# A change to a kernel

A Trainium2 kernel in raw Bass. Each change is traced through the code before it is run; then its result is given, and at the end why.

## The inputs

From the reference program:

~~~python
D_MODEL = 1024
BATCH = 1
SEQ = 256
DEPTH = 1
NORM_EPS = 1e-5
ATT_HEAD_DIM = 128
ATT_HEADS_PER_GROUP = 4
DILATED_GROUPS = ((128, 1), (512, 4), (2048, 16))
N_ATT_GROUPS = len(DILATED_GROUPS)
N_ATT_HEADS = N_ATT_GROUPS * ATT_HEADS_PER_GROUP
ATT_OUT_WIDTH = ATT_HEADS_PER_GROUP * ATT_HEAD_DIM
REL_BUCKETS = 32
REL_MAX_DIST = 2048
RET_HEADS = 4
RET_DK = 128
RET_DV = 256
RET_CHUNK = 128
ROPE_BASE = 10000.0
PROJ_SPLITS = (
    N_ATT_HEADS * ATT_HEAD_DIM, N_ATT_HEADS * ATT_HEAD_DIM, N_ATT_HEADS * ATT_HEAD_DIM,
    RET_HEADS * RET_DK, RET_HEADS * RET_DK,
    RET_HEADS * RET_DV, RET_HEADS * RET_DV,
    D_MODEL, D_MODEL,
)
PROJ_WIDTH = sum(PROJ_SPLITS)
PROJ_OFFSETS = tuple(int(v) for v in np.cumsum(PROJ_SPLITS)[:-1])
N_EXPERTS = 32
TOP_K = 4
D_EXPERT = 1024
SWIGLU_LIMIT = 7.0
SWIGLU_ALPHA = 1.702
MOE_BLOCK = 256
kernel_name = "hybrid_dilated_retention_moe_block"
_drawn_inputs = setup_inputs
def setup_inputs(seed: int = 0) -> dict:
    key = jax.random.key(seed)
    ks = jax.random.split(key, 16)
    D = D_MODEL
    nrm = jax.random.normal
    ret_w = RET_HEADS * RET_DV
    return {
        "x": nrm(ks[0], (BATCH, SEQ, D), jnp.float32),
        "norm_mix_g": 1.0 + 0.02 * nrm(ks[1], (DEPTH, D), jnp.float32),
        "w_in": nrm(ks[2], (DEPTH, D, PROJ_WIDTH), jnp.float32) * D ** -0.5,
        "rel_bias": 0.5 * nrm(ks[3], (REL_BUCKETS, N_ATT_HEADS), jnp.float32),
        "w_att_branch": nrm(ks[4], (DEPTH, ATT_OUT_WIDTH, D), jnp.float32) * ATT_OUT_WIDTH ** -0.5,
        "w_ret_branch": nrm(ks[5], (DEPTH, ret_w, D), jnp.float32) * ret_w ** -0.5,
        "w_out": nrm(ks[6], (DEPTH, D, D), jnp.float32) * D ** -0.5,
        "norm_ffn_g": 1.0 + 0.02 * nrm(ks[7], (DEPTH, D), jnp.float32),
        "w_router": nrm(ks[8], (DEPTH, D, N_EXPERTS), jnp.float32) * D ** -0.5,
        "b_router": 0.01 * nrm(ks[9], (DEPTH, N_EXPERTS), jnp.float32),
        "w1": nrm(ks[10], (DEPTH, N_EXPERTS, D, 2 * D_EXPERT), jnp.float32) * D ** -0.5,
        "b1": 0.01 * nrm(ks[11], (DEPTH, N_EXPERTS, 2 * D_EXPERT), jnp.float32),
        "w2": nrm(ks[12], (DEPTH, N_EXPERTS, D_EXPERT, D), jnp.float32) * D_EXPERT ** -0.5,
        "b2": 0.01 * nrm(ks[13], (DEPTH, N_EXPERTS, D), jnp.float32),
        "norm_final_g": 1.0 + 0.02 * nrm(ks[14], (D,), jnp.float32),
    }
def setup_inputs(seed=0):
    import zlib
    import numpy as np
    out = dict(_drawn_inputs(seed))
    spreads = {}
    factors = {'b1': 8.0, 'b2': 8.0, 'norm_final_g': 2.874}
    for name, (base, spread) in spreads.items():
        noise = np.random.default_rng([zlib.crc32(name.encode()), seed]).standard_normal(out[name].shape)
        drawn = base * np.exp(spread * noise) if base else spread * noise
        out[name] = jnp.asarray(drawn.astype(out[name].dtype))
    for name, factor in factors.items():
        out[name] = (out[name] * factor).astype(out[name].dtype)
    return out
~~~

## The kernel

This version passes the check below. Parts that the changes do not touch are left out, as marked.

~~~python
from contextlib import ExitStack
import numpy as np
import concourse.bass as bass
from concourse import mybir
ALU = mybir.AluOpType
ACT = mybir.ActivationFunctionType
AX = mybir.AxisListType
F32 = mybir.dt.float32
F32R = mybir.dt.float32r
BF16 = mybir.dt.bfloat16
I32 = mybir.dt.int32
U32 = mybir.dt.uint32
P = 128
D = 1024
T = 256
KC = D // P
TT = T // P
EPS = 1e-5
HALF = 512
# ... lines 20 to 27 left out
DV = 256
N_EXP = 32
TOP_K = 4
F = 1024
CAP = 64
# ... lines 33 to 57 left out
def host_constants():
# ... lines 59 to 73 left out
    before = (p[:, None] < p[None, :]).astype(f)
# ... lines 75 to 86 left out
    for g, (window, dilation) in enumerate(WINDOWS):
# ... lines 88 to 93 left out
def hybrid_block_kernel(nc, x_in, g_mix, w_in, rel_bias, w_att, w_ret, w_out, g_ffn, w_router, b_router,
                        w1, b1, w2, b2, g_final, c_early, c_lasting, c_decay, c_onehot, c_mask, c_item,
                        c_expert, out):
    with ExitStack() as ctx:
        def sb(name, shape, dt=F32):
            return ctx.enter_context(nc.sbuf_tensor(name, shape, dt))
        def sem(name):
            return ctx.enter_context(nc.semaphore(name))
        ps = ctx.enter_context(nc.psum_tensor("ps", [P, 8, HALF], F32))
        psf = ps[:, :, :].rearrange("p b n -> p (b n)")
        def bank(b, n=1):
            return psf[:, b * HALF:(b + n) * HALF]
        w1_ring = sb("w1_ring", [P, KC, 2 * F])
        w1_ring_end = nc.sbuf_base
        w2_ring = sb("w2_ring", [P, FQ, D])
        w1_flat = w1_ring[:, :, :].rearrange("p k n -> p (k n)")
        w2_flat = w2_ring[:, :, :].rearrange("p k n -> p (k n)")
        win = [w1_flat[:, b * KC * HALF:(b + 1) * KC * HALF].rearrange("p (k n) -> p k n", k=KC)
               for b in range(W_BUFS)]
        w_parts = nc.alloc_sbuf_tensor_at("w_parts", [P, UNITS, 2, 2, HALF], F32R, offset=w1_ring_end - 4 * UNITS * 4 * HALF)
        A_QK = sb("A_QK", [P, 8192 + 2048])
        retT_hi = nc.alloc_sbuf_tensor_at("retT_hi", [P, KC, T], F32R, offset=nc.sbuf_base - 4 * 10240 + 4 * 4096)
        behind_watt = nc.alloc_sbuf_tensor_at("behind_watt", [P, UNIT_WORDS], F32, offset=nc.sbuf_base - 4 * 2048)
# ... lines 117 to 125 stand in the diff
        xb = sb("xb", [P, TT, D])
        hT_lo = nc.alloc_sbuf_tensor_at("hT_lo", [P, KC, T], F32R, offset=nc.sbuf_base - 4 * TT * D)
        behind_xb = nc.alloc_sbuf_tensor_at("behind_xb", [P, UNIT_WORDS], F32, offset=nc.sbuf_base - 4 * UNIT_WORDS)
        gain = sb("gain", [P, D])
        attT_lo = nc.alloc_sbuf_tensor_at("attT_lo", [P, SLOTS, T], F32R, offset=nc.sbuf_base - 4 * D)
        lasting = sb("lasting", [P, 5 * P])
        before_bf = sb("before_bf", [P, P], BF16)
        ones_bf = sb("ones_bf", [P, P], BF16)
        wr_sb = sb("wr_sb", [P, KC, N_EXP])
        br_sb = sb("br_sb", [P, N_EXP])
        item_sb = sb("item_sb", [1, P])
        expert_sb = sb("expert_sb", [P, N_EXP])
        g_col = sb("g_col", [P, KC])
        g_rows = sb("g_rows", [KC, P])
        small = sb("small", [P, 192])
        bias_sb = sb("bias_sb", [P, 2 * F + D], BF16)
# ... lines 142 to 151 left out
        vA = A_W[:, 0:3072].rearrange("p (t n) -> p t n", t=TT)
        vR = A_W[:, 3072:5120].rearrange("p (t n) -> p t n", t=TT)
        wout = A_W[:, 0:8192].rearrange("p (k n) -> p k n", k=KC)
        rel_sb = A_W[0:REL_BUCKETS, 7168:7168 + N_ATT_HEADS]
        onehot_sb = A_W[0:REL_BUCKETS, 7200:7584]
        mask_sb = A_W[0:N_ATT_HEADS, 7584:7968]
# ... lines 158 to 162 left out
        st = w2_flat[:, 6400:7936].rearrange("p (h i) -> p h i", h=RH)
        rtmp = w2_flat[:, 4096:5120]
        merged = gr[:, :, :].rearrange("p a n -> p (a n)").rearrange("p (h t n) -> p h t n", h=2, t=TT)
        wret = w2_flat.rearrange("p (k n) -> p k n", k=KC)
        xT = [A_W[:, 5120 - 1024 * t:6144 - 1024 * t].rearrange("p (k q) -> p k q", k=KC) for t in range(TT)]
# ... lines 168 to 183 stand in the diff
        gexp = top[:, 96:104].rearrange("p (t j) -> p t j", t=TT)
        gden = top[:, 104:106]
        lowest = top[:, 106:108].rearrange("p (t j) -> p t j", t=TT)
        sel1 = A_W[:, 0:CAP // 2].bitcast(BF16)
        sel2 = A_W[:, CAP // 2:CAP].bitcast(BF16)
        sc_w = A_W[:, 256:256 + T]
# ... lines 190 to 199 stand in the diff
        scratch = nc.dram_tensor("bias_scratch", (N_ATT_HEADS, 384), F32, kind="Internal").ap()
        ssq, rstd = small[:, 0:2], small[:, 2:4]
        negmax = small[:, 8:16]
        denom = small[:, 16:24]
        rden = small[:, 24:32]
# ... lines 205 to 280 left out
        s_x2 = sem("residual_ready")
# ... lines 282 to 284 left out
        s_res = sem("residual_in_psum")
        s_lsq = sem("last_squares_summed")
        s_xt = sem("x_transposed")
        s_xte = sem("x_transposed_stored")
        s_lg = sem("logits_done")
# ... lines 290 to 296 stand in the diff
        s_bias = sem("bias_parts_rounded")
        s_rest_b = sem("bias_rests_ready")
        s_fin = sem("final_ready")
# ... lines 300 to 308 stand in the diff
            def __init__(self, name):
                self.w1_used = sem(f"{name}_w1_used")
                self.w2_used = sem(f"{name}_w2_used")
                self.sel1 = sem(f"{name}_first_bias_row_chosen")
                self.sel2 = sem(f"{name}_second_bias_row_chosen")
                self.slots = sem(f"{name}_slots_ready")
                self.wslots = sem(f"{name}_gated_slots_ready")
                self.gathered = sem(f"{name}_gathered")
# ... lines 317 to 326 left out
        main, extra = Steps("main"), Steps("extra")
# ... lines 328 to 369 left out
        HALVES = [(t, h, slice(h * HALF, (h + 1) * HALF)) for t in range(TT) for h in range(2)]
# ... lines 371 to 373 left out
        def branch_views(r):
            h, n = divmod(r, UNITS + 2)
            cols = slice(h * HALF, (h + 1) * HALF)
# ... lines 377 to 383 left out
        def _(sp):
# ... lines 385 to 398 left out
            for g in range(1, 17):
# ... lines 400 to 406 left out
                if g == 2:
                    for part in range(3):
                        rows = slice(part * N_EXP, (part + 1) * N_EXP)
                        sp.dma_start(bias_f[rows, 0:2 * F], b1).then_inc(s_bload, 16)
                        sp.dma_start(bias_f[rows, 2 * F:2 * F + D], b2).then_inc(s_bload, 16)
# ... lines 412 to 428 left out
            sp.dma_start(wout[:, 5:8, :], w_out[5 * P:D, :].rearrange("(k p) n -> p k n", p=P)).then_inc(s_woutb, 16)
# ... lines 430 to 486 left out
            for n, (t, h, cols) in enumerate(HALVES):
                sp.wait_ge(s_fin, n + 1)
                sp.dma_start(out[t * P:(t + 1) * P, cols], xb[:, t, cols]).then_inc(s_out, 16)
            sp.wait_ge(s_out, 16 * 2 * TT)
        @block.gpsimd
        def _(pool):
# ... lines 493 to 498 left out
            for c in range(3):
                cols = slice(c * D, (c + 1) * D)
                if c:
                    pool.wait_ge(s_bias, 4 * c)
                pool.tensor_copy(bias[:, cols], bias_f[:, cols]).then_inc(s_bias, 1)
                for part in (1, 2):
                    rows = slice(part * N_EXP, (part + 1) * N_EXP)
                    pool.wait_ge(s_bias, 4 * c + part)
                    pool.tensor_tensor(bias_f[rows, cols], bias_f[rows, cols], bias[rows, cols], ALU.subtract)\
                        .then_inc(s_rest_b, 1)
                    pool.wait_ge(s_rest_b, 3 * c + part)
                    pool.tensor_copy(bias[rows, cols], bias_f[rows, cols]).then_inc(s_bias, 1)
                rows = slice(2 * N_EXP, 3 * N_EXP)
                pool.wait_ge(s_bias, 4 * c + 3)
                pool.tensor_tensor(bias_f[rows, cols], bias_f[rows, cols], bias[rows, cols], ALU.subtract)\
                    .then_inc(s_rest_b, 1)
                pool.wait_ge(s_rest_b, 3 * c + 3)
                pool.tensor_copy(bias[rows, cols], bias_f[rows, cols]).then_inc(s_bias, 1)
            pool.wait_ge(s_bias, 12)
            pool.wait_ge(s_gain, 16)
            def gain_residual(t):
                for h in range(2):
                    pool.wait_ge(s_x2, 2 * t + h + 1)
# ... lines 522 to 540 stand in the diff
            def store_projection(g):
                b = 2 * (g % 2)
                act.wait_ge(s_wu, UNITS * (g + 1))
                if g < GROUPS:
                    act.activation(turned(A_QK[:, g * 1024:(g + 1) * 1024]), rows_of(bank(b, 2)), ACT.Copy)\
                        .then_inc(s_proje, 1)
                elif g < 8:
                    act.activation(A_QK[:, g * 1024:(g + 1) * 1024], bank(b, 2), ACT.Copy).then_inc(s_proje, 1)
                elif g < 11:
                    act.activation(vA[:, :, (g - 8) * HALF:(g - 7) * HALF], ps[:, b:b + 2, :], ACT.Copy).then_inc(s_proje, 1)
                elif g < 13:
                    act.activation(vR[:, :, (g - 11) * HALF:(g - 10) * HALF], ps[:, b:b + 2, :], ACT.Copy).then_inc(s_proje, 1)
                elif g < 15:
                    act.activation(gr[:, :, (g - 13) * HALF:(g - 12) * HALF], ps[:, b:b + 2, :], ACT.Silu).then_inc(s_proje, 1)
                else:
                    to = (gateA, gateR)[(g - 15) // 2][:, :, (g - 15) % 2 * HALF:((g - 15) % 2 + 1) * HALF]
                    act.activation(to, ps[:, b:b + 2, :], ACT.Sigmoid).then_inc(s_proje, 1)
            def high(u):
# ... lines 559 to 565 left out
                act.activation(hi, raw, ACT.Copy).then_inc(s_wh, 1)
# ... lines 567 to 581 left out
            act.activation(rstd, rstd, ACT.Sqrt).then_inc(s_root, 1)
            def high_tokens(b):
                act.wait_ge(s_ht, b + 1)
                act.wait_ge(s_gcol, 1)
                for c in range(2 * b, 2 * b + 2):
                    last = act.activation(hT_hi[:, c, :], ps[:, 4 + b, (c % 2) * T:(c % 2 + 1) * T], ACT.Copy,
                                          scale=gmix_col[:, c:c + 1])
                last.then_inc(s_hte, 1)
# ... lines 590 to 592 left out
            act.activation(xn[:, 1, HALF:D], xb[:, 1, HALF:D], ACT.Copy, scale=rstd[:, 1:2]).then_inc(s_ha, 1)
# ... lines 594 to 603 left out
            act.dma_start(br_sb[:, :], bass.AP(b_router.tensor, 0, [[0, P], [1, N_EXP]])).then_inc(s_small, 16)
            act.dma_start(item_sb[:, :], c_item).then_inc(s_small, 16)
            act.dma_start(expert_sb[:, :], c_expert).then_inc(s_small, 16)
# ... lines 607 to 624 left out
            def store_pt(s):
                for g in range(GROUPS):
# ... lines 627 to 629 left out
                    act.activation(ptb[:, s % 2, g, :], ps[:, 4 + g, 0:384], ACT.Copy).then_inc(s_pte, 1)
# ... lines 631 to 651 left out
            def high_branch(r):
# ... lines 653 to 655 left out
                act.activation(hi, raw, ACT.Copy).then_inc(s_wh, 1)
            def high_out(k):
# ... lines 658 to 660 left out
                act.activation(hi, raw, ACT.Copy).then_inc(s_wh, 1)
            def merged_high(j):
                act.wait_ge(s_mt, j + 1)
                act.activation(mergedT_hi[:, 2 * j:2 * j + 2, :].rearrange("p c t -> p (c t)"), bank(j % 2), ACT.Copy)\
# ... lines 665 to 673 left out
            act.dma_start(gain[:, :], bass.AP(g_ffn.tensor, 0, [[0, P], [1, D]])).then_inc(s_gain, 16)
# ... lines 675 to 680 left out
            for k in range(UNITS, KC):
                high_out(k)
            def square(n):
                t, h, cols = HALVES[n]
                act.wait_ge(s_x2, n + 1)
                if n:
                    act.wait_ge(s_x2sq, n)
                act.activation(squares, x2[:, t, cols], ACT.Square, accum_out=ssq2[:, n:n + 1])\
                    .then_inc(s_x2sq, 1)
            def high_part(n):
# ... lines 691 to 705 stand in the diff
            act.activation(warm, warm, ACT.Sqrt)
            square(0)
            square(1)
            root(0)
            high_part(0)
            high_part(1)
            for h in range(2):
                act.wait_ge(s_xt, h + 1)
                act.activation(xT[0][:, 4 * h:4 * h + 4, :].rearrange("p k q -> p (k q)"), bank(h), ACT.Copy)\
# ... lines 715 to 735 stand in the diff
            act.dma_start(gain[:, :], bass.AP(g_final.tensor, 0, [[0, P], [1, D]])).then_inc(s_gain, 16)
            def store_x(s, i):
                act.wait_ge(s.gathered, i + 1)
                act.activation(XT.rearrange("p k s -> p (k s)"), bank(2), ACT.Copy).then_inc(s.x, 1)
            def sigmoid(s, i):
                act.wait_ge(s.g, i + 1)
                act.activation(sg, gl, ACT.Sigmoid, scale=ALPHA).then_inc(s.sig, 1)
            def store_act(s, i):
                act.wait_ge(s.at, i + 1)
                act.activation(actT, bank(2), ACT.Copy).then_inc(s.ate, 1)
# ... lines 746 to 759 left out
            with act.If(n > 0):
# ... lines 761 to 765 left out
                act.activation(unused, eps_col, ACT.Copy)
            act.activation(warm, warm, ACT.Sqrt)
            for t in range(TT):
                act.wait_ge(*((s_scattered, N_EXP + 1) if t else (s_first, 1)))
                act.activation(junk, bank(4 + 2 * t, 2), ACT.Square, accum_out=ssum[:, t:t + 1]).then_inc(s_lsq, 1)
                act.wait_ge(s_lsq, t + 1)
                act.activation(ssum[:, t:t + 1], ssum[:, t:t + 1], ACT.Sqrt, bias=eps_col, scale=1.0 / D)\
                    .then_inc(s_lroot, 1)
        @block.tensor
        def _(pe):
# ... lines 776 to 789 left out
            pe.transpose(ps[:, 3, 0:KC], g_rows[:, :], ident[0:KC, 0:KC]).then_inc(s_gt, 1)
# ... lines 791 to 800 left out
            def project(g):
# ... lines 802 to 804 left out
                for u in range(UNITS):
                    pe.wait_ge(s_wl, UNITS * g + u + 1)
                    for kk in range(2):
                        k = 2 * u + kk
                        first, last = k == 0, k == KC - 1
                        hi, lo = w_parts[:, u, 0, kk, :], w_parts[:, u, 1, kk, :]
                        if g < 8:
                            for c in range(4):
                                o = ps[:, b + c // 2, (c % 2) * T:(c % 2 + 1) * T]
                                wh, wl = hi[:, c * P:(c + 1) * P], lo[:, c * P:(c + 1) * P]
                                pe.matmul(o, wh, hT_hi[:, k, :], start=first and c % 2 == 0, stop=False,
                                          skip_group_check=True)
# ... lines 817 to 825 left out
            def project_first():
                def products(u, w, tokens, opens, closes):
                    for kk in range(2):
                        k = 2 * u + kk
                        for c in range(4):
                            o = ps[:, c // 2, (c % 2) * T:(c % 2 + 1) * T]
                            mm = pe.matmul(o, w[:, kk, c * P:(c + 1) * P], tokens[:, k, :],
                                           start=opens and k == 0 and c % 2 == 0, stop=closes and k == KC - 1,
                                           skip_group_check=True)
# ... lines 835 to 991 left out
            def logits(t, ks):
                for k in ks:
                    mm = pe.matmul(ps[:, t, 0:N_EXP], xT[t][:, k, :], wr_sb[:, k, :],
                                   start=(k == 0), stop=(k == KC - 1))
                return mm
            def fill(b, count):
                for _ in range(count):
                    pe.matmul(ps[:, b, P:2 * P], ones_bf[:, :], ones_bf[:, :], start=True, stop=True)
# ... lines 1000 to 1011 left out
            for t in range(TT):
                for k in range(UNITS, KC):
# ... lines 1014 to 1018 left out
                        transpose_x2(0)
                mm.then_inc(s_wo, 1)
            pe.wait_ge(s_wr, KC)
            pe.wait_ge(s_bf, 1)
            pe.wait_ge(s_xte, 2)
# ... lines 1024 to 1034 stand in the diff
            pe.matmul(ps[:, 3, 64:96], ones_bf[:, :], mask_bf[:, 0, :], start=True, stop=False)
            pe.matmul(ps[:, 3, 64:96], ones_bf[:, :], mask_bf[:, 1, :], start=False, stop=True).then_inc(s_pos, 1)
# ... lines 1037 to 1056 stand in the diff
                for j in range(W1_ROWS):
                    k = u * W1_ROWS + j
                    for c in range(4):
                        o = ps[CAP * (c % 2):CAP * (c % 2) + CAP, c // 2, :]
                        mm = pe.matmul(o, XT[:, k, :], tile[:, j, c * HALF:(c + 1) * HALF],
                                       start=(k == 0), stop=(k == KC - 1))
                return mm
            def hidden_bias(s, i):
                pe.wait_ge(s.sel1, i + 1)
                for c in range(4):
                    o = ps[CAP * (c % 2):CAP * (c % 2) + CAP, c // 2, :]
                    pe.matmul(o, sel1[0:BIAS_ROWS, :], bias[:, c * HALF:(c + 1) * HALF], start=False, stop=False)
# ... lines 1069 to 1083 left out
            def transpose_act(s, i):
                pe.wait_ge(s.act, i + 1)
                for j in range(4):
                    mm = pe.transpose(ps[:, 2, j * P:(j + 1) * P], act_sb[:, j * P:(j + 1) * P], ident)
# ... lines 1088 to 1161 left out
            pe.wait_ge(s_res, TT)
# ... lines 1163 to 1192 left out
        def _(dve):
            chain = [0]
            def link(ins):
                chain[0] += 1
                ins.then_inc(s_dve, 1)
                dve.wait_ge(s_dve, chain[0])
            def root_mean_square():
                dve.wait_ge(s_sq, TT)
                dve.tensor_scalar(rstd, ssq, 1.0 / D, EPS, ALU.mult, ALU.add).then_inc(s_ms, 1)
                dve.wait_ge(s_root, 1)
                link(dve.reciprocal(rstd, rstd))
            def low(u):
                raw, hi, lo = unit_views(u)
                dve.wait_ge(s_wh, u + 1)
                dve.tensor_tensor(lo, raw, hi.bitcast(F32), ALU.subtract).then_inc(s_wl, 1)
# ... lines 1208 to 1210 left out
            def low_tokens(b):
                dve.wait_ge(s_hte, b + 1)
                for c in range(2 * b, 2 * b + 2):
                    last = dve.scalar_tensor_tensor(hT_lo[:, c, :], ps[:, 4 + b, (c % 2) * T:(c % 2 + 1) * T],
                                                    gmix_col[:, c:c + 1], hT_hi[:, c, :].bitcast(F32),
                                                    ALU.mult, ALU.subtract)
                last.then_inc(s_htl, 1)
            for b in range(2):
                for t in range(TT):
                    last = scale_tokens(t, slice(2 * b * P, 2 * (b + 1) * P))
                last.then_inc(s_h, 1)
                if b == 0:
                    dve.wait_ge(s_gt, 1)
                    dve.tensor_copy(gmix_col, ps[:, 3, 0:KC]).then_inc(s_gcol, 1)
            scale_tokens(0, slice(HALF, D)).then_inc(s_h, 1)
# ... lines 1226 to 1236 left out
            dve.tensor_tensor(tab_sb, ps[0:N_ATT_HEADS, 7, 0:384], mask_sb, ALU.add).then_inc(s_tabd, 1)
# ... lines 1238 to 1246 left out
            for i in range(2):
# ... lines 1248 to 1252 left out
                dve.tensor_tensor(qk[:, 6 + i, :, :], qk[:, 6 + i, :, :], rt4, ALU.add).then_inc(s_rotd, 1)
# ... lines 1254 to 1272 left out
            def softmax_scales(s):
                dve.wait_ge(s_exp, 2 * s + 2)
                link(dve.reciprocal(rden[:, 2 * s:2 * s + 2], denom[:, 2 * s:2 * s + 2]))
                for t, keys in enumerate((slice(0, P), slice(P, 384))):
                    dve.tensor_scalar(probs[:, s % 2, :, keys], probs[:, s % 2, :, keys],
                                      rden[:, 2 * s + t:2 * s + t + 1], None, ALU.mult).then_inc(s_norm, 1)
            def store_att(s):
# ... lines 1280 to 1282 left out
                dve.tensor_tensor(attT_lo[:, s, :], turned(ps[:, 7, 0:T]), rows_of(attT_hi[:, s, :].bitcast(F32)),
                                  ALU.subtract).then_inc(s_pvl, 1)
# ... lines 1285 to 1294 left out
            for h in range(RH):
                dve.wait_ge(s_rs, h + 1)
                dve.tensor_tensor(st[:, h, 0:T], ps[:, 4 + h, 0:T], decay[:, h, :], ALU.mult)
                dve.tensor_tensor(st[:, h, T:384], ps[:, 4 + h, T:384], decay[:, h, 0:P], ALU.mult).then_inc(s_rse, 1)
# ... lines 1299 to 1303 left out
            for t in range(TT):
                dve.wait_ge(s_ro, t + 1)
                for h in range(RH):
                    last = dve.bn_stats(bns[:, 4 * t + h, :], ret_head(t, h))
            link(last)
            for n in range(8):
                last = dve.bn_aggr(mv[:, n, :], bns[:, n, :])
            link(last)
            dve.tensor_scalar(rrstd, mv[:, :, 1], EPS, None, ALU.add).then_inc(s_rv, 1)
# ... lines 1313 to 1317 left out
            for t in range(TT):
                for h in range(RH):
                    n = 4 * t + h
                    last = dve.tensor_scalar(gr[:, t, h * DV:(h + 1) * DV], gr[:, t, h * DV:(h + 1) * DV],
                                             rrstd[:, n:n + 1], None, ALU.mult)
                link(last)
                for h in range(RH):
                    n = 4 * t + h
                    last = dve.scalar_tensor_tensor(gr[:, t, h * DV:(h + 1) * DV], ret_head(t, h), mv[:, n, 0:1],
                                                    gr[:, t, h * DV:(h + 1) * DV], ALU.subtract, ALU.mult)
                last.then_inc(s_rg, 1)
# ... lines 1329 to 1333 left out
            for k in range(KC):
                dve.tensor_scalar(wr_sb[:, k, :], wr_sb[:, k, :], g_col[:, k:k + 1], None, ALU.mult).then_inc(s_wr, 1)
            def low_branch(r):
                raw, hi, lo = branch_views(r)
                dve.wait_ge(s_wh, LAST_UNIT + r + 1)
                dve.tensor_tensor(lo, raw, hi.bitcast(F32), ALU.subtract).then_inc(s_wl, 1)
            def low_out(k):
                raw, hi, lo = wout_views(k)
                dve.wait_ge(s_wh, LAST_BRANCH + k + 1)
                dve.tensor_tensor(lo, raw, hi.bitcast(F32), ALU.subtract).then_inc(s_wl, 1)
            def gate_att(h, b):
                cols = slice(h * HALF, (h + 1) * HALF)
                dve.wait_ge(s_proje, 17)
                dve.wait_ge(s_wu, BRANCH_DONE[2 * h])
                dve.tensor_tensor(gateA[:, :, cols], gateA[:, :, cols], ps[:, b:b + TT, :], ALU.mult).then_inc(s_atg, 1)
            def merge(h, b):
                cols = slice(h * HALF, (h + 1) * HALF)
# ... lines 1351 to 1354 left out
                dve.tensor_tensor(merged[:, h], gateA[:, :, cols], gateR[:, :, cols], ALU.add).then_inc(s_mg, 1)
            def merged_low(j):
                dve.wait_ge(s_mt, 2 * (j // 2) + 2)
                dve.wait_ge(s_mh, j + 1)
                dve.tensor_tensor(mergedT_lo[:, 2 * j:2 * j + 2, :].rearrange("p c t -> p (c t)"), bank(j % 2),
                                  mergedT_hi[:, 2 * j:2 * j + 2, :].rearrange("p c t -> p (c t)").bitcast(F32),
                                  ALU.subtract).then_inc(s_ml, 1)
            for b in range(4):
                dve.wait_ge(s_rte, b + 1)
                dve.tensor_tensor(retT_lo[:, 2 * b:2 * b + 2, :].rearrange("p c t -> p (c t)"), bank(4 + b),
                                  retT_hi[:, 2 * b:2 * b + 2, :].rearrange("p c t -> p (c t)").bitcast(F32),
                                  ALU.subtract).then_inc(s_rtl, 1)
# ... lines 1367 to 1385 left out
            for k in range(UNITS, KC):
                low_out(k)
            def residual(t):
                dve.wait_ge(s_x[t], 32)
                dve.wait_ge(s_wo, t + 1)
                for h in range(2):
                    cols = slice(h * HALF, (h + 1) * HALF)
                    dve.tensor_tensor(in_unit_rows(x2[:, t, cols]), by_unit_row(xb[:, t, cols]),
                                      by_unit_row(bank(4 + 2 * t + h)), ALU.add).then_inc(s_x2, 1)
            def residual_scale(t):
                dve.wait_ge(s_x2sq, 2 * t + 2)
                dve.tensor_scalar(rstd[:, t:t + 1], ssq2[:, 2 * t:2 * t + 1], ssq2[:, 2 * t + 1:2 * t + 2], D * EPS, ALU.add,
                                  ALU.add).then_inc(s_ms2, 1)
# ... lines 1399 to 1443 stand in the diff
                    last = dve.tensor_scalar(s_one[:, t, :], slot_ids[:, 0:CAP], posm[:, t, bass.ds(col, 1)], None,
                                             ALU.is_equal)
                last.then_inc(s.slots, 1)
            def choose_bias(tile, done, col):
# ... lines 1448 to 1453 stand in the diff
            for b in range(1, 4):
                last = dve.tensor_scalar(posm[:, :, b * N_EXP:(b + 1) * N_EXP], posm[:, :, 3 * N_EXP:], -1.0 - b * CAP,
                                         None, ALU.add)
            link(last)
            dve.wait_ge(s_tke, TT)
            link(dve.reciprocal(gden, gden))
            for t in range(TT):
                last = dve.tensor_scalar(gexp[:, t, :], gexp[:, t, :], gden[:, t:t + 1], None, ALU.mult)
            link(last)
            shares = gexp.rearrange("p t (j a) -> p t j a", a=1).broadcast_to([P, TT, TOP_K, N_EXP])
            link(dve.tensor_tensor(weighed, chosen, shares, ALU.mult))
            link(dve.tensor_reduce(gates[:, :, 0:N_EXP], weighed.rearrange("p t j e -> p t e j"), AX.X, ALU.add))
# ... lines 1466 to 1468 left out
            for b in range(4):
                last = dve.tensor_scalar(keys[:, b * N_EXP:(b + 1) * N_EXP], lists[0:1, 96:128],
                                         float(b * CAP) if b else 1.0e9, None, ALU.is_gt)
            link(last)
            link(dve.tensor_reduce(lists[0:1, 64:65], keys, AX.X, ALU.add))
            link(dve.tensor_copy(list_i[0:1, 0:1], lists[0:1, 64:65]))
            link(dve.tensor_tensor(keys, keys, item_sb[:, :], ALU.mult))
            link(dve.max(lists[0:1, 64:72], keys))
            link(dve.match_replace(keys, lists[0:1, 64:72], keys, 0.0))
            link(dve.max(lists[0:1, 72:80], keys))
            link(dve.tensor_scalar(lists[0:1, 64:80], lists[0:1, 64:80], -1.0, float(P), ALU.mult, ALU.add))
            link(dve.tensor_scalar(lists[0:1, 64:80], lists[0:1, 64:80], float(P - 1), None, ALU.min))
            dve.tensor_copy(list_i[0:1, 16:32], lists[0:1, 64:80])
            for b in range(1, 4):
                last = dve.tensor_scalar(lists[0:1, 80:96] if b == 1 else lists[0:1, 96 + 16 * (b - 2):112 + 16 * (b - 2)],
                                         lists[0:1, 64:80], float(b * N_EXP), -float(N_EXP), ALU.is_ge, ALU.mult)
            link(last)
            for b in range(3):
                link(dve.tensor_tensor(lists[0:1, 64:80], lists[0:1, 64:80], lists[0:1, 80 + 16 * b:96 + 16 * b], ALU.add))
            dve.tensor_copy(list_i[0:1, 32:48], lists[0:1, 64:80]).then_inc(s_table, 1)
            dve.wait_ge(s_table, 1)
            def gated_slots(s, i, col):
                for t in range(TT):
                    last = dve.tensor_scalar(s_w[:, t, :], slot_ids, posm[:, t, bass.ds(col, 1)],
                                             gates[:, t, bass.ds(col, 1)], ALU.is_equal, ALU.mult)
                last.then_inc(s.wslots, 1)
# ... lines 1495 to 1498 left out
            def activate(s, i):
                dve.tensor_scalar(gl, bank(0), LIMIT, None, ALU.min).then_inc(s.g, 1)
                dve.tensor_scalar(ul, bank(1), LIMIT, -LIMIT, ALU.min, ALU.max).then_inc(s.chain, 1)
                dve.wait_ge(s.chain, i * 2 + 1)
                dve.wait_ge(s.g, i + 1)
                dve.scalar_tensor_tensor(ul, ul, 1.0, gl, ALU.add, ALU.mult).then_inc(s.chain, 1)
                dve.wait_ge(s.chain, i * 2 + 2)
                dve.wait_ge(s.sig, i + 1)
                dve.tensor_tensor(act_sb.rearrange("s (j p) -> s j p", j=W2_ROWS),
                                  ul.rearrange("s (p j) -> s j p", j=W2_ROWS),
                                  sg.rearrange("s (p j) -> s j p", j=W2_ROWS), ALU.mult).then_inc(s.act, 1)
            def store_y(s, i):
                dve.tensor_copy(y_sb, bank(3)).then_inc(s.ye, 1)
            def store_scatter(s, i):
                dve.wait_ge(s.sw, i + 1)
                dve.tensor_copy(sc_w, ps[:, 2, 0:T]).then_inc(s.swe, 1)
# ... lines 1515 to 1520 stand in the diff
            slots(main, 2, 2)
            with dve.Fori(0, N_EXP - 2) as i:
                gated_slots(main, i, i)
                hidden_done(i + 1)
                activate(main, i + 1)
                choose_bias(sel1, main.sel1, i + 2)
                dve.wait_ge(main.gathered, i + 3)
# ... lines 1528 to 1562 left out
            for n, (t, h, cols) in enumerate(HALVES):
# ... lines 1564 to 1566 left out
                dve.scalar_tensor_tensor(xb[:, t, cols], bank(4 + 2 * t + h), ssum[:, t:t + 1], gain[:, cols],
                                         ALU.mult, ALU.mult).then_inc(s_fin, 1)
# ... lines 1569 to 1591 left out
~~~

## The check

Each version is built for the chip and then run in the instruction-level simulator with its race detector on. The run must end, and the outputs must be finite and agree with the reference within bounds. A version can fail by a data race, a semaphore race, a deadlock, NaN or inf, wrong values, a read of memory that it has not written, or a refusal by the build. The simulator fills memory that was never written with NaN and refuses most reads of bytes that still belong to an earlier tile.

## Change 1, to the kernel above

~~~diff
--- before.py
+++ after.py
@@ -117,9 +117,11 @@
         retT_lo = sb("retT_lo", [P, KC, T], F32R)
         A_W = sb("A_W", [P, 8192])
         hT_hi = nc.alloc_sbuf_tensor_at("hT_hi", [P, KC, T], F32R, offset=nc.sbuf_base - 4 * 8192 + 4 * 5120)
+        xs_lo = nc.alloc_sbuf_tensor_at("xs_lo", [P, TT, D], F32R, offset=nc.sbuf_base - 4 * 8192 + 4 * 2048)
+        s_one = nc.alloc_sbuf_tensor_at("s_one", [P, TT, CAP], F32R, offset=nc.sbuf_base - 4 * 8192 + 4 * 5632)
         A_PT = sb("A_PT", [P, 2304])
         mergedT_hi = nc.alloc_sbuf_tensor_at("mergedT_hi", [P, KC, T], F32R, offset=nc.sbuf_base - 4 * 2304)
-        xs = nc.alloc_sbuf_tensor_at("xs", [P, 3, TT, D], BF16, offset=nc.sbuf_base - 4 * 2304)
+        xs_hi = nc.alloc_sbuf_tensor_at("xs_hi", [P, TT, D], F32R, offset=nc.sbuf_base - 4 * 2304)
         gr = sb("gr", [P, TT, D])
         mergedT_lo = nc.alloc_sbuf_tensor_at("mergedT_lo", [P, KC, T], F32R, offset=nc.sbuf_base - 4 * TT * D)
         attT_hi = sb("attT_hi", [P, SLOTS, T], F32R)
@@ -168,16 +170,13 @@
         squares = A_W[:, 3072:3072 + HALF]
         junk = w2_flat[:, 0:D]
         xg = A_W[:, 0:2048].rearrange("p (t d) -> p t d", t=TT)
-        rest = A_W[:, 2048:4096].rearrange("p (t d) -> p t d", t=TT)
         x2 = A_W[:, 6144:8192].rearrange("p (t d) -> p t d", t=TT)
-        chosen = A_W[:, 4096:4096 + TT * TOP_K * N_EXP].rearrange("p (t j e) -> p t j e", t=TT, j=TOP_K)
+        chosen = A_W[:, 5888:5888 + TT * TOP_K * N_EXP].rearrange("p (t j e) -> p t j e", t=TT, j=TOP_K)
         weighed = A_W[:, 4352:4352 + TT * TOP_K * N_EXP].rearrange("p (t j e) -> p t j e", t=TT, j=TOP_K)
         posm = A_W[:, 4608:4864].rearrange("p (t c) -> p t c", t=TT)
         gates = A_W[:, 4864:5120].rearrange("p (t c) -> p t c", t=TT)
         top = A_W[:, 5120:5376]
         s_w = A_W[:, 5376:5632].rearrange("p (t s) -> p t s", t=TT)
-        s_one = A_W[:, 5632:5696].bitcast(BF16).rearrange("p (t s) -> p t s", t=TT)
-        mask_f = A_W[:, 5696:5760].rearrange("p (t e) -> p t e", t=TT)
         lists = A_W[0:1, 5760:5888]
         list_i = lists.bitcast(I32)
         ids = top[:, 16:32].rearrange("p (t j) -> p t j", t=TT)
@@ -190,10 +189,10 @@
         XT = A_W[:, 512:1024].rearrange("p (k s) -> p k s", k=KC)
         gl = A_W[:, 1024:1536]
         ul = A_W[:, 1536:2048]
-        sg = A_W[:, 2048:2560]
-        act_sb = A_W[:, 2560:3072]
-        actT = A_W[:, 3072:3584]
-        y_sb = A_W[:, 3584:4096]
+        sg = A_W[:, 6144:6656]
+        act_sb = A_W[:, 6656:7168]
+        actT = A_W[:, 7168:7680]
+        y_sb = A_W[:, 7680:8192]
         bias = bias_sb[0:BIAS_ROWS, :]
         bias_f = w2_flat[0:BIAS_ROWS, 4096:7168]
         mask_bf = sb("mask_bf", [P, TT, N_EXP], BF16)
@@ -290,7 +289,6 @@
         s_tk = sem("top_values_ready")
         s_tke = sem("gate_exps_done")
         s_mask = sem("routing_masks_ready")
-        s_maskf = sem("float_routing_masks_ready")
         s_pos = sem("positions_done")
         s_table = sem("routing_tables_ready")
         s_bload = sem("biases_loaded")
@@ -300,9 +298,6 @@
         s_scattered = sem("scattered")
         s_wr = sem("router_scaled")
         s_hi = sem("xn_high_parts")
-        s_rest = sem("xn_rests_ready")
-        s_mid = sem("xn_middle_parts")
-        s_rest2 = sem("xn_second_rests_ready")
         s_lo = sem("xn_low_parts")
         s_bf = sem("bf16_tables_ready")
         class Steps:
@@ -522,19 +517,11 @@
                     cols = slice(h * HALF, (h + 1) * HALF)
                     pool.tensor_tensor(in_unit_rows(xg[:, t, cols]), in_unit_rows(x2[:, t, cols]),
                                        by_unit_row(gain[:, cols]), ALU.mult).then_inc(s_xg, 1)
-            def second_rest(n, t, h):
-                cols = slice(h * HALF, (h + 1) * HALF)
-                pool.wait_ge(s_mid, n + 1)
-                pool.tensor_tensor(rest[:, t, cols], rest[:, t, cols], xs[:, 1, t, cols], ALU.subtract)\
-                    .then_inc(s_rest2, 1)
             gain_residual(0)
             gain_residual(1)
-            second_rest(0, 0, 0)
-            second_rest(1, 0, 1)
-            second_rest(2, 1, 0)
-            second_rest(3, 1, 1)
             pool.wait_ge(s_lo, 2 * TT)
             pool.memset(sc_w, 0.0).then_inc(main.swe, 1)
+            pool.wait_ge(s_res, TT)
             pool.memset(y_sb, 0.0).then_inc(main.ye, 1)
         @block.scalar
         def _(act):
@@ -691,15 +678,7 @@
                 t, h, cols = HALVES[n]
                 act.wait_ge(s_xg, n + 1)
                 act.wait_ge(s_r2, t + 1)
-                act.activation(xs[:, 0, t, cols], xg[:, t, cols], ACT.Copy, scale=rstd[:, t:t + 1]).then_inc(s_hi, 1)
-            def middle_part(n):
-                t, h, cols = HALVES[n]
-                act.wait_ge(s_rest, n + 1)
-                act.activation(xs[:, 1, t, cols], rest[:, t, cols], ACT.Copy).then_inc(s_mid, 1)
-            def low_part(n):
-                t, h, cols = HALVES[n]
-                act.wait_ge(s_rest2, n + 1)
-                act.activation(xs[:, 2, t, cols], rest[:, t, cols], ACT.Copy).then_inc(s_lo, 1)
+                act.activation(xs_hi[:, t, cols], xg[:, t, cols], ACT.Copy, scale=rstd[:, t:t + 1]).then_inc(s_hi, 1)
             def root(t):
                 act.wait_ge(s_ms2, t + 1)
                 act.activation(rstd[:, t:t + 1], rstd[:, t:t + 1], ACT.Sqrt, scale=1.0 / D).then_inc(s_root2, 1)
@@ -715,21 +694,15 @@
                     .then_inc(s_xte, 1)
             square(2)
             square(3)
-            middle_part(0)
             root(1)
             high_part(2)
             high_part(3)
-            middle_part(1)
-            middle_part(2)
-            middle_part(3)
-            for n in range(4):
-                low_part(n)
+            act.wait_ge(main.gathered, 1)
+            act.activation(XT.rearrange("p k s -> p (k s)"), bank(2), ACT.Copy).then_inc(main.x, 1)
             act.wait_ge(s_tk, 1)
             for t in range(TT):
                 act.activation(gexp[:, t, :], top[:, 8 * t:8 * t + 4], ACT.Exp, bias=lowest[:, t, :],
                                accum_out=gden[:, t:t + 1]).then_inc(s_tke, 1)
-            act.wait_ge(main.gathered, 1)
-            act.activation(XT.rearrange("p k s -> p (k s)"), bank(2), ACT.Copy).then_inc(main.x, 1)
             for t in range(TT):
                 act.activation(by_unit_row(bank(4 + 2 * t, 2)), in_unit_rows(x2[:, t, :]), ACT.Copy).then_inc(s_res, 1)
             act.wait_ge(s_xg, 2 * TT)
@@ -1024,11 +997,12 @@
             logits(0, range(4))
             transpose_x2(1)
             logits(0, range(4, KC)).then_inc(s_lg, 1)
-            fill(1, 8)
+            pe.wait_ge(s_xte, 3)
+            logits(1, range(4))
             pe.wait_ge(s_xte, 4)
-            logits(1, range(KC)).then_inc(s_lg, 1)
-            fill(2, 30)
-            pe.wait_ge(s_mask, 1)
+            logits(1, range(4, KC)).then_inc(s_lg, 1)
+            fill(2, 20)
+            pe.wait_ge(s_mask, TT)
             pe.matmul(ps[:, 3, 0:32], before_bf[:, :], mask_bf[:, 0, :], start=True, stop=True)
             pe.matmul(ps[:, 3, 32:64], before_bf[:, :], mask_bf[:, 1, :], start=True, stop=False)
             pe.matmul(ps[:, 3, 32:64], ones_bf[:, :], mask_bf[:, 0, :], start=False, stop=True)
@@ -1037,20 +1011,20 @@
             def gather(s, i):
                 pe.wait_ge(s.slots, i + 1)
                 for k in range(KC):
-                    for part in range(3):
+                    for part in range(2):
                         for t in range(TT):
-                            mm = pe.matmul(ps[:, 2, k * CAP:(k + 1) * CAP], xs[:, part, t, k * P:(k + 1) * P],
-                                           s_one[:, t, :], start=(part == 0 and t == 0), stop=(part == 2 and t == 1))
+                            mm = pe.matmul(ps[:, 2, k * CAP:(k + 1) * CAP], (xs_hi, xs_lo)[part][:, t, k * P:(k + 1) * P],
+                                           s_one[:, t, :], start=(part == 0 and t == 0), stop=(part == 1 and t == 1))
                 mm.then_inc(s.gathered, 1)
             def gather_first():
                 pe.wait_ge(main.slots, 1)
-                for part, ready in enumerate((s_hi, s_mid, s_lo)):
+                for part, ready in enumerate((s_hi, s_lo)):
                     pe.wait_ge(ready, 2 * TT)
                     for k in range(KC):
                         for t in range(TT):
-                            mm = pe.matmul(ps[:, 2, k * CAP:(k + 1) * CAP], xs[:, part, t, k * P:(k + 1) * P],
+                            mm = pe.matmul(ps[:, 2, k * CAP:(k + 1) * CAP], (xs_hi, xs_lo)[part][:, t, k * P:(k + 1) * P],
                                            s_one[:, t, :], start=(part == 0 and k == 0 and t == 0),
-                                           stop=(part == 2 and t == 1), skip_group_check=True)
+                                           stop=(part == 1 and t == 1), skip_group_check=True)
                 mm.then_inc(main.gathered, 1)
             def hidden_unit(flat, u):
                 tile = w1_tile(flat)
@@ -1399,45 +1373,39 @@
                 dve.wait_ge(s_root2, t + 1)
                 dve.reciprocal(rstd[:, t:t + 1], rstd[:, t:t + 1]).then_inc(s_r2, 1)
                 dve.wait_ge(s_r2, t + 1)
-            def first_rest(n):
+            def low_part(n):
                 t, h, cols = HALVES[n]
                 dve.wait_ge(s_hi, n + 1)
-                dve.scalar_tensor_tensor(rest[:, t, cols], xg[:, t, cols], rstd[:, t:t + 1], xs[:, 0, t, cols],
-                                         ALU.mult, ALU.subtract).then_inc(s_rest, 1)
+                dve.scalar_tensor_tensor(xs_lo[:, t, cols], xg[:, t, cols], rstd[:, t:t + 1], xs_hi[:, t, cols].bitcast(F32),
+                                         ALU.mult, ALU.subtract).then_inc(s_lo, 1)
             residual(0)
             residual_scale(0)
-            first_rest(0)
-            first_rest(1)
+            low_part(0)
+            low_part(1)
             residual(1)
             for h in range(2):
                 dve.wait_ge(s_xt, h + 3)
                 dve.tensor_copy(xT[1][:, 4 * h:4 * h + 4, :].rearrange("p k q -> p (k q)"), bank(2 + h)).then_inc(s_xte, 1)
             residual_scale(1)
-            first_rest(2)
-            first_rest(3)
             lg = [top[:, 32 + t * 32:64 + t * 32] for t in range(TT)]
             best = top[:, 0:16].rearrange("p (t j) -> p t j", t=TT)
-            for t in range(TT):
+            def choose_experts(t):
                 dve.wait_ge(s_lg, t + 1)
-                last = dve.scalar_tensor_tensor(lg[t], ps[:, t, 0:N_EXP], rstd[:, t:t + 1],
-                                                br_sb[:, :], ALU.mult, ALU.add)
-            link(last)
-            for t in range(TT):
-                last = dve.max(best[:, t, :], lg[t])
-            link(last)
-            for t in range(TT):
-                last = dve.max_index(ids[:, t, :].bitcast(U32), best[:, t, :], lg[t])
-            link(last)
-            experts = expert_sb[:, :].rearrange("p (a b e) -> p a b e", a=1, b=1).broadcast_to([P, TT, TOP_K, N_EXP])
-            owners = ids[:, :, 0:TOP_K].bitcast(U32).rearrange("p t (j a) -> p t j a", a=1).broadcast_to([P, TT, TOP_K, N_EXP])
-            link(dve.tensor_tensor(chosen, experts, owners, ALU.is_equal))
-            dve.tensor_reduce(mask_bf[:, :, :], chosen.rearrange("p t j e -> p t e j"), AX.X, ALU.max).then_inc(s_mask, 1)
-            dve.tensor_reduce(mask_f, chosen.rearrange("p t j e -> p t e j"), AX.X, ALU.max).then_inc(s_maskf, 1)
+                link(dve.scalar_tensor_tensor(lg[t], ps[:, t, 0:N_EXP], rstd[:, t:t + 1], br_sb[:, :], ALU.mult, ALU.add))
+                link(dve.max(best[:, t, :], lg[t]))
+                link(dve.max_index(ids[:, t, :].bitcast(U32), best[:, t, :], lg[t]))
+                experts = expert_sb[:, :].rearrange("p (a e) -> p a e", a=1).broadcast_to([P, TOP_K, N_EXP])
+                owners = ids[:, t, 0:TOP_K].bitcast(U32).rearrange("p (j a) -> p j a", a=1).broadcast_to([P, TOP_K, N_EXP])
+                link(dve.tensor_tensor(chosen[:, t], experts, owners, ALU.is_equal))
+                dve.tensor_reduce(mask_bf[:, t, :], chosen[:, t].rearrange("p j e -> p e j"), AX.X, ALU.max).then_inc(s_mask, 1)
+            choose_experts(0)
+            low_part(2)
+            choose_experts(1)
             dve.tensor_scalar(lowest, best[:, :, 0:1], -1.0, None, ALU.mult).then_inc(s_tk, 1)
-            dve.wait_ge(s_maskf, 1)
+            dve.wait_ge(s_mask, TT)
             dve.wait_ge(s_pos, 1)
             link(dve.scalar_tensor_tensor(posm[:, :, 3 * N_EXP:], ps[:, 3, 0:64].rearrange("p (t e) -> p t e", t=TT), 1.0,
-                                          mask_f, ALU.add, ALU.mult))
+                                          mask_bf[:, :, :], ALU.add, ALU.mult))
             link(dve.tensor_scalar(posm[:, :, 0:N_EXP], posm[:, :, 3 * N_EXP:], -1.0, None, ALU.add))
             def slots(s, i, col):
                 for t in range(TT):
@@ -1448,6 +1416,8 @@
                 dve.tensor_scalar(tile[0:BIAS_ROWS, :], lasting[0:BIAS_ROWS, 2 * P:2 * P + CAP],
                                   own[0:BIAS_ROWS, bass.ds(col, 1)], None, ALU.mult).then_inc(done, 1)
             slots(main, 0, 0)
+            low_part(3)
+            dve.wait_ge(s_lo, 2 * TT)
             choose_bias(sel1, main.sel1, 0)
             choose_bias(sel2, main.sel2, 0)
             dve.tensor_scalar(lists[0:1, 96:128], ps[0:1, 3, 64:96], 0.0, None, ALU.add)
@@ -1515,6 +1485,7 @@
             dve.wait_ge(main.gathered, 1)
             slots(main, 1, 1)
             dve.wait_ge(s_used, W1_UNITS)
+            dve.wait_ge(s_res, TT)
             activate(main, 0)
             choose_bias(sel1, main.sel1, 1)
             dve.wait_ge(main.gathered, 2)
~~~

### Trace

1. The hunks in order.
- Allocations: `xs_lo` F32R at A_W words 2048:4096, `s_one` F32R at A_W 5632:5760, `xs_hi` F32R at A_PT words 0:2048, replacing the three-part bf16 `xs`.
- Views: `rest` and `mask_f` are gone. `chosen` moves to 5888:6144. `sg`, `act_sb`, `actT`, `y_sb` move from 2048:4096 to 6144:8192.
- Semaphores `s_maskf`, `s_rest`, `s_mid`, `s_rest2` are removed.
- Pool: second rests removed; `pool.wait_ge(s_res, TT)` before the `y_sb` memset.
- ACT: one high part per half; middle and low parts removed; the first XT copy now precedes the exps.
- PE: logits(1) split on `s_xte` 3 and 4, `fill(1, 8)` removed, `fill(2, 20)`, `s_mask` waited to 2, gathers of two parts in F32R.
- DVE: `low_part`, per-token-tile `choose_experts`, `mask_bf` in the position product, `low_part(3)` after slots, waits on `s_lo` and `s_res`.

2. A_W map of the late phase in words: xg 0:2048, xs_lo 2048:4096, weighed 4352:4608, posm 4608:4864, gates 4864:5120, top 5120:5376, s_w 5376:5632, s_one 5632:5760 (2*64 words), lists 5760:5888, chosen 5888:6144 (256 words), x2 6144:8192. No two of these meet. The views that do share are xT[0] at 5120:6144, xT[1] at 4096:5120, `squares` at 3072:3584, and the small expert tiles over xg and x2.

3. Does `chosen` overwrite xT[0] (chunks k=6,7 are 5888:6144) while PE reads it? Its writer is in `choose_experts(t)`, after `dve.wait_ge(s_lg, t + 1)`. The first `s_lg` sits on the last matmul of `logits(0, range(4, KC))`, and matmuls complete in program order, so xT[0] is finished. The same wait covers `top`, and `s_one` comes later still. posm and gates lie in xT[1]; they follow `s_pos`, hence both logits.

4. Does xs_lo collide with `squares`? `low_part(0)` and `(1)` write 2048:3072. `low_part(2)` writes 3072:3584, exactly `squares`. DVE has by then passed `dve.wait_ge(s_x2sq, 2 * t + 2)` with t=1, value 4, so all four squares have completed. Ordered.

5. Does xs_hi overwrite mergedT_hi too soon? Both start at A_PT and hold 2048 words; mergedT_hi chunk k occupies 256k:256k+256. With KC=8 and two chunks per unit, UNITS is 4. The high parts of t=0 write 0:1024, chunks 0 to 3. They follow x2 of t=0, thus `s_wo` 1, while PE may still be running t=1 over `for k in range(UNITS, KC)`, chunks 4 to 7, words 1024:2048. These are disjoint. High parts 2 and 3 write 1024:2048 and follow `s_x2` 3, hence `s_wo` 2. The loop over k below UNITS stands in left-out lines; it precedes the printed loop, since each tile's `s_wo` closes its sum, provided it covers both t there. The old high part of t=0 reached only word 512, so chunks 2 and 3 of t=1 are the new exposure. The printed split of the loop points to their being consumed earlier.

6. Are the xs parts ready and correct? ACT writes `xs_hi` as F32R from xg times rstd. DVE waits `s_hi` n+1 and writes the same product minus `xs_hi...bitcast(F32)` to F32R. This is the high and low form used for hT. `s_one` is 0 or 1, exact. Both matmul operands are F32R, and every writer writes through an F32R handle. In `gather_first`, start is set only at part 0, k 0, t 0: it clears bank 2's bits, later columns overwrite first and then add; part 1 adds everywhere. In `gather`, each k's start clears bits for groups already complete. Stop falls at part 1, t 1. Values hold.

7. Semaphore counts on `s_xte`: ACT gives 1 and 2, DVE 3 and 4. DVE's copies wait `s_xt` 3, which comes from `transpose_x2(1)`, issued after PE's wait for 2. So value 3 can only be the first DVE copy, xT[1] chunks 0:4, which is what `logits(1, range(4))` reads. Bank 1 was emptied by ACT before value 2. Fill writes bank 2 only after value 4, and the position matmuls in bank 3 likewise.

8. `choose_experts` by hand: t=0 reads bank 0 while PE works in bank 1, then links logits, max, max_index, comparison; each dependent read is behind a `link` wait. `experts` and `owners` are [P,4,32], matching `chosen[:, t]`. The reduce gives [P,32] and `s_mask` 1, then 2 after t=1. PE waits for 2, so both masks exist. DVE waits for 2 too before reading `mask_bf`, whose bf16 0 and 1 are exact; only one input of that instruction is PSUM. `lowest` reads best of both tiles, both linked.

9. Is there a cycle from the moved ACT copy? ACT now waits `main.gathered` 1 before the exps. `gather_first` needs slots 1, `s_hi` 4, `s_lo` 4. DVE gives slots after `s_pos`, then `low_part(3)`, needing only high_part(3), which ACT issues earlier. DVE's `s_tke` wait comes after these. The call place of `gather_first` is left out; its printed waits need nothing from after `s_tke`. ACT then gives `s_tke` and `s_res`. The new `s_res` waits in Pool and DVE depend on ACT work that needs only `s_tk` and the gather. PE itself waits `s_res` later. No cycle appears.

10. Small tiles over xg: `sel1`, `sel2` write 0:64 after `dve.wait_ge(s_lo, 2 * TT)`, and ACT's reads of xg ended with `s_hi`. XT at 512:1024 follows gathered, which followed `s_lo` 4. `sc_w` memset waits `s_lo` 4. All xg readers are done in each case.

11. Small tiles over x2: readers are ACT squares and residual copies, Pool gains, PE transposes. `act_sb` is written by DVE after `dve.wait_ge(s_res, TT)`, and DVE already passed `s_xt` 4 and `s_hi` 4, the latter behind Pool's `s_xg`. `sg` waits `s.g`, behind that same DVE wait. `actT` waits `s.at`, later. The `y_sb` memset waits `s_res` 2 and `s_lo` 4, and the latter is behind DVE's `s_xt` waits. Bytes of xs_lo at 2048:4096, read until the last gather, have no printed late writer now.

12. The order of the Pool memset and DVE's first `store_y` runs through PE waits in left-out lines; the memset keeps its `main.ye` increment, so the wait that needed value 1 still gets it. No removed semaphore is waited on in any printed line, and removed names have no printed use.

13. Weighing: no printed line gives a fault. The riskiest access is xs_hi over mergedT_hi, closed by the `s_wo` order with the k split at UNITS, part of it unseen; next is the reuse of x2, closed by the `s_res` waits. The forecast is that the version passes.

Verdict before the run: it passes the check (chance of passing: 86 in 100).

### Result

The version passed the check. It also gave the right result on a Trainium2 chip.

## Why change 1 passed

A near version failed with a data race:

~~~text
RaceCondition: Single-core race (core 0)
WRITE(xs_lo_57) without proper synchronization with prior op WRITE(behind_xb_59) that updates ring_unit_loaded9 to 16, but this WRITE only waited on ring_unit_loaded9 >= 0. The prior op is SDMA packets on HWDGE queue of SP (qSPDynamicHW) engines 0,1,2,3,4,5,6,7,8,9,10,11,12,13,14,15 (#69 on engine 0).
Prior Instruction I-160 :  SP DMACopy wait:S[residual_ready]>=4 out=[dt.float32@behind_xb_59_set:[[4096, 128], [1, 4096]]] in=[dt.float32@in_w2_set+524288:[[4096, 128], [1, 4096]]] queue=qSPDynamicHW mode=Copy oob_is_err=True cce_op=AluOpType.bypass single_packet=False ant_dge_precooked=True  update:S[ring_unit_loaded9]+=16
[cut]
~~~

From that version to this one:

~~~diff
--- before.py
+++ after.py
@@ -118,4 +118,5 @@
         A_W = sb("A_W", [P, 8192])
         hT_hi = nc.alloc_sbuf_tensor_at("hT_hi", [P, KC, T], F32R, offset=nc.sbuf_base - 4 * 8192 + 4 * 5120)
+        xs_lo = nc.alloc_sbuf_tensor_at("xs_lo", [P, TT, D], F32R, offset=nc.sbuf_base - 4 * 8192 + 4 * 2048)
         s_one = nc.alloc_sbuf_tensor_at("s_one", [P, TT, CAP], F32R, offset=nc.sbuf_base - 4 * 8192 + 4 * 5632)
         A_PT = sb("A_PT", [P, 2304])
@@ -124,5 +125,4 @@
         gr = sb("gr", [P, TT, D])
         mergedT_lo = nc.alloc_sbuf_tensor_at("mergedT_lo", [P, KC, T], F32R, offset=nc.sbuf_base - 4 * TT * D)
-        xs_lo = nc.alloc_sbuf_tensor_at("xs_lo", [P, TT, D], F32R, offset=nc.sbuf_base - 4 * TT * D)
         attT_hi = sb("attT_hi", [P, SLOTS, T], F32R)
         xb = sb("xb", [P, TT, D])
@@ -190,8 +190,8 @@
         gl = A_W[:, 1024:1536]
         ul = A_W[:, 1536:2048]
-        sg = A_W[:, 2048:2560]
-        act_sb = A_W[:, 2560:3072]
-        actT = A_W[:, 3072:3584]
-        y_sb = A_W[:, 3584:4096]
+        sg = A_W[:, 6144:6656]
+        act_sb = A_W[:, 6656:7168]
+        actT = A_W[:, 7168:7680]
+        y_sb = A_W[:, 7680:8192]
         bias = bias_sb[0:BIAS_ROWS, :]
         bias_f = w2_flat[0:BIAS_ROWS, 4096:7168]
@@ -522,4 +522,5 @@
             pool.wait_ge(s_lo, 2 * TT)
             pool.memset(sc_w, 0.0).then_inc(main.swe, 1)
+            pool.wait_ge(s_res, TT)
             pool.memset(y_sb, 0.0).then_inc(main.ye, 1)
         @block.scalar
@@ -1485,4 +1486,5 @@
             slots(main, 1, 1)
             dve.wait_ge(s_used, W1_UNITS)
+            dve.wait_ge(s_res, TT)
             activate(main, 0)
             choose_bias(sel1, main.sel1, 1)
~~~

The most exposed new buffer is `xs_lo`, written by DVE in `low_part` while SP streams expert weights into reused SBUF. `behind_xb` is a weight tile of `UNIT_WORDS` words, 4096 by the message, ending at the end of `xb`. `xb` holds 2048 words, so the tile reaches 2048 words further back, over `attT_hi` and, if `attT_hi` is under 2048 words, the tail of `gr`.

The near version put `xs_lo` over `gr`. The message names the pair: the SP DMACopy into `behind_xb_59`, which waited on `residual_ready` >= 4, and a write of `xs_lo_57` that waited on `ring_unit_loaded9` >= 0, that is, on nothing. `residual_ready` protects what the residual sum reads, not low parts written after it.

The passing version allocates `xs_lo` with `offset=nc.sbuf_base - 4 * 8192 + 4 * 2048`, inside `A_W`, which `behind_xb` does not reach. `xs_hi` is safe too: `gr` and `xb` alone fill 4096 words behind the tile's end, and `A_PT` lies before them.

The move displaced `sg`, `act_sb`, `actT` and `y_sb` onto `x2`. ACT still copies `x2` to PSUM, so `dve.wait_ge(s_res, TT)` and `pool.wait_ge(s_res, TT)` order that reuse. Leaving those out is not run. The deciding rule, that overlapping bytes need a semaphore order between an SP DMA's write and another engine's write, comes from the message and the code.

The trace in hindsight. The forecast was right. Steps 4 and 11 carried it: `low_part(2)` on 3072:3584 comes after four squares, and the tiles over `x2` stand behind `s_res`. The gap is an omission: no step sets `behind_xb`, or any weight load, against `xs_lo` or `xs_hi`, and step 13 ranks `xs_hi` over mergedT_hi first, not the placement that failed nearby. Steps 5, 9 and 12 rested partly on left-out lines (the first half of the output loop, the call of `gather_first`, PE's waits before `store_y`); the pass settles those doubts for the checker, and the correct chip run agrees.

To carry over. When a change places a buffer over reused SBUF, compute the reach of every weight tile allocated backwards from a later `nc.sbuf_base`, and check that its load waits for the new buffer's last access, not only for the old occupant's.
